# A change to a kernel

A Trainium2 kernel in raw Bass. Each change is traced through the code before it is run; then its result is given, and at the end why.

## The inputs

From the reference program:

~~~python
D_MODEL = 1024
BATCH = 1
SEQ = 256
DEPTH = 2
CHUNK = 64
N_A_LAYERS = DEPTH // 2
N_B_LAYERS = DEPTH - N_A_LAYERS
RWKV_HEAD = 64
RWKV_HEADS = D_MODEL // RWKV_HEAD
DECAY_LORA = 64
A_LORA = 64
GATE_LORA = 160
LNX_EPS = 64e-5
DA_HEAD_DIM = 64
DA_HEADS = D_MODEL // (2 * DA_HEAD_DIM)
DA_V_DIM = 2 * DA_HEAD_DIM
ROPE_DIM = DA_HEAD_DIM // 4
ROPE_THETA = 500000.0
Q_BLOCK = 128
SUBLN_EPS = 1e-5
D_FF = ((8 * D_MODEL + 3 * 256 - 1) // (3 * 256)) * 256
NORM_EPS = 1e-6
DEPTH_2 = 1
GRID_W = 64
CTX_LEN = 256
HG_DIM = 128
HG_WIDTH = D_MODEL // 2
HG_HEADS = HG_WIDTH // HG_DIM
MLP_WIDTH = D_MODEL - HG_WIDTH
MLP_HEADS = 4
MLP_DIM = MLP_WIDTH // MLP_HEADS
MLP_CHUNK = 128
SCAN_CHUNK = 32
MIX_WIDTH = HG_WIDTH + MLP_WIDTH
PROJ_WIDTH = 5 * HG_WIDTH + 2 * MLP_WIDTH
D_FF_2 = 2816
CONV_W = 3
EPS = 1e-6
_drawn_inputs = setup_inputs
def setup_inputs(seed=0):
    out = dict(first_inputs(seed))
    for name, value in second_inputs(seed + 1).items():
        if name != "x":
            out[name + "_2"] = value
    return out
def setup_inputs(seed=0):
    import zlib
    import numpy as np
    out = dict(_drawn_inputs(seed))
    spreads = {}
    factors = {'rw_w1': 3.411,
     'rw_w2': 3.428,
     'rw_lnx_w': 4.044,
     'kv_g': 3.62,
     'k_norm_g': 5.536,
     'da_q_norm_g': 5.339,
     'da_lam_q2': 3.422,
     'da_subln_g': 5.789,
     'ctx_2': 8.0,
     'c_ctx_2': 8.0,
     'b_ada_2': 3.47,
     'norm_mix_2': 2.689,
     'norm_ffn_2': 2.844,
     'hg_norm_2': 6.037,
     'sgu_norm_g_2': 4.995,
     'sgu_norm_b_2': 8.0,
     'b_spatial_2': 5.621,
     'conv_b_2': 8.0}
    for name, (base, spread) in spreads.items():
        noise = np.random.default_rng([zlib.crc32(name.encode()), seed]).standard_normal(out[name].shape)
        drawn = base * np.exp(spread * noise) if base else spread * noise
        out[name] = __import__('jax').numpy.asarray(drawn.astype(out[name].dtype))
    for name, factor in factors.items():
        out[name] = (out[name] * factor).astype(out[name].dtype)
    return out
~~~

## The kernel

This version passes the check below. Parts that the changes do not touch are left out, as marked.

~~~python
import concourse.bass as bass
from concourse import mybir
from contextlib import ExitStack
import math
import numpy as np
F32 = mybir.dt.float32
F32R = mybir.dt.float32r
I32 = mybir.dt.int32
ALU = mybir.AluOpType
ACT = mybir.ActivationFunctionType
AXX = mybir.AxisListType.X
P = 128
D = 1024
KT = D // P
S = 256
TT = S // P
CH = 64
FF = 2816
FT = FF // P
# ... lines 20 to 22 left out
DECAY_SCALE = math.exp(-0.5)
LAM_INIT = 0.8 - 0.6 * math.exp(-0.3 * 1)
# ... lines 25 to 33 stand in the diff
        ("norm_ffn", 8), ("norm_final", 8), ("k_norm", 1), ("q_norm", 1), ("subln", 1), ("hg_norm", 4),
        ("conv_b", FT), ("conv_w", 9 * FT), ("b_ada", 48), ("c", 16)]
# ... lines 36 to 38 left out
def offsets(table):
    at, out = 0, {}
    for name, n in table:
        out[name] = (at, n)
        at += n
    return out, at
# ... lines 45 to 47 left out
W_AT, N_WIDE = offsets([("lora1", 1), ("lora2", 1), ("k", 2), ("r", 2), ("v", 2), ("o", 2), ("gu0", 11), ("kv", 4), ("aq", 2),
                        ("awo", 2), ("gu1", 11), ("ada", 12), ("in", 7), ("mo", 2), ("gu2", 11)])
IN_ORDER = (0, 1, 3, 2, 4, 5, 6)
IN_TOKENS = (3, 6)
# ... lines 52 to 66 stand in the diff
    wide("av", 2, "kv", 2)
    wide("ctx", 3, "in")
# ... lines 69 to 83 stand in the diff
        sbuf_at = [(nc.sbuf_base + 63) // 64 * 64]
        def sb(name, shape, dt=F32):
            place_of[name] = sbuf_at[0]
            sbuf_at[0] += (math.prod(shape[1:]) * 4 + 63) // 64 * 64
            return nc.alloc_sbuf_tensor_at(name, shape, dt, offset=place_of[name])
        def rounded(name, of, shape):
            return nc.alloc_sbuf_tensor_at(name, shape, F32R, offset=place_of[of])
        sems = {}
        def sem(name):
# ... lines 93 to 100 stand in the diff
        buf = [sb(f"buf{i}", [P, KT, S]) for i in range(12)]
# ... lines 102 to 108 stand in the diff
            return col[:, COL_AT[name][0] + i:COL_AT[name][0] + i + n]
        def const(name, i=0, n=P):
            return con[:, CON_AT[name][0] + i:CON_AT[name][0] + i + n]
        def flat(t):
            return t[:, :, :].rearrange("p a b -> p (a b)")
        def piece(t, j):
            return flat(t)[:, 512 * j:512 * (j + 1)]
# ... lines 116 to 123 left out
        def place(key):
            b = len(order) % NBANK
            jobs[key] = (b, uses[b])
            uses[b] += 1
            order.append(key)
# ... lines 129 to 159 left out
        for cb in range(KT):
# ... lines 161 to 195 left out
        place(("norm", 1))
        for c in range(11):
            plan_gu(0, c)
# ... lines 199 to 207 stand in the diff
        for j in range(4):
            place(("aksum", j))
        plan_tokens("av", 0, [("av", 0), ("av", 1)])
# ... lines 211 to 213 left out
        plan_tokens("av", 1, [("av", 2), ("av", 3)])
        for j in range(4):
            place(("aqrot", j))
        for h in range(8):
            place(("s", h, 0))
            place(("s", h, 1))
            if h % 2 == 0 and h < 6:
                plan_tokens("ctx", h // 2, [("ctx", h // 2, 0), ("ctx", h // 2, 1)])
# ... lines 222 to 272 left out
        place(("norm", 7))
        full = [sem(f"bank_full{b}") for b in range(NBANK)]
        free = [sem(f"bank_free{b}") for b in range(NBANK)]
        slot_full = [sem(f"slot_full{r}") for r in range(RING)]
        def bank_of(key):
            return banks[jobs[key][0]]
        def wait_full(eng, key):
            b, use = jobs[key]
            eng.wait_ge(full[b], use + 1)
# ... lines 282 to 284 left out
        def wait_unit(eng, u):
            end = unit_end[u]
            if end[0] == "unit_used":
# ... lines 288 to 311 stand in the diff
            def go(self, ins):
                self.n += 1
                ins.then_inc(self.sem, 1)
            def settle(self):
                self.eng.wait_ge(self.sem, self.n)
            def step(self, ins):
                self.go(ins)
                self.settle()
# ... lines 320 to 341 left out
        ROWS_X, GRID = S // 64, 64
# ... lines 343 to 348 stand in the diff
        v_t, y_t = buf[7], buf[3]
# ... lines 350 to 390 left out
        ada = tiny[:, 0:96].rearrange("p (e c) -> p e c", c=2)
# ... lines 392 to 405 left out
        ISS = CH ** -0.5
# ... lines 407 to 429 stand in the diff
                sp.wait_ge(sem("out_done"), 16 * KT)
            @block.tensor
            def _(pe):
                mm = nc.tensor.matmul
# ... lines 434 to 438 left out
                def close(ins, key):
                    ins.then_inc(full[jobs[key][0]], 1)
                def arrived(stage, i, half):
                    u = UNIT_NO[(stage, i, half)]
                    pe.wait_ge(sem("unit_low"), u + 1)
                    return unit_views(u)[1:]
# ... lines 445 to 453 left out
                def norm(n):
# ... lines 455 to 500 left out
                def down_proj(n):
                    for cb in range(KT):
                        bank = open_bank(("dn", n, cb))
                        for half in range(2):
                            w = arrived(f"dn{n}", cb, half)
                            for k in range(FT // 2):
                                f = FT // 2 * half + k
                                if cb == 0:
                                    pe.wait_ge(sem("act_ready"), FT * n + f + 1)
                                last = split_mm(bank[:, 0:S], [z[:, k, :] for z in w], (act_low(f), act_high(f)), f == 0, f == FT - 1)
                            if half:
                                close(last, ("dn", n, cb))
# ... lines 513 to 515 left out
                norm(0)
                wl0, wl1 = arrived("lora1", 0, 0), arrived("lora1", 0, 1)
                for i, (c0, m, src) in enumerate([(0, 64, 0), (64, 64, 1), (128, 128, 2), (256, 32, 2)]):
                    bank = open_bank(("l1", i))
                    for kt in range(KT):
                        wait_part(f"mix{src}", kt)
# ... lines 522 to 544 stand in the diff
                project("r", "mix4")
                for c in range(2):
                    tokens("v", c, [("v", 2 * c), ("v", 2 * c + 1)], "mix5", c == 0)
                for name, src in (("bt", b_t), ("kt", k_t)):
                    pe.wait_ge(sem("tilde_ready"), 2 if name == "bt" else 3)
                    for j in range(2):
                        bank = open_bank((name, j))
                        for i in range(4):
                            last = nc.tensor.transpose(bank[:, i * P:(i + 1) * P], src[:, 4 * j + i, 0:P], ident)
                        close(last, (name, j))
                pe.wait_ge(sem("tilde_ready"), 4)
                for pair in PAIRS:
# ... lines 557 to 586 left out
                    for l in range(1, LEV):
                        for g in pair:
# ... lines 589 to 592 left out
                            for j in range(4):
                                s_ = slice(j * P, (j + 1) * P)
                                last = mm(bank[:, s_], nm[:, s_], xt[:, s_], start=True, stop=True)
                            close(last, ("y", g, l))
                        for g in pair:
# ... lines 598 to 604 left out
                            for j in range(4):
                                s_ = slice(j * P, (j + 1) * P)
                                last = mm(bank[:, s_], x[:, s_], y[:, s_], start=True, stop=True)
                            close(last, ("dxt", g, l))
                        if l < LEV - 1:
                            for g in pair:
                                nm, x, xt, y = (work[:, g % 2, i, :] for i in range(4))
                                bank = open_bank(("dx", g, l))
                                for j in range(4):
                                    s_ = slice(j * P, (j + 1) * P)
                                    last = mm(bank[:, s_], y[:, s_], x[:, s_], start=True, stop=True)
                                close(last, ("dx", g, l))
                    for what in ("q0", "sa0", "st", "q1", "sa1", "yt"):
                        for g in pair:
# ... lines 619 to 650 left out
                            else:
                                for hd in range(2):
                                    o = hd * CH
                                    for c in range(2):
                                        dst = bank[o:o + CH, c * P:(c + 1) * P]
                                        mm(dst, (sa0, sa1)[c][:, o:o + CH], sc[:, 2 * c + hd, P:2 * P], start=True, stop=False)
                                        last = mm(dst, v_tokf[:, c, g * P + o:g * P + o + CH], sc[:, 2 * c + hd, 3 * P:4 * P],
                                                  start=False, stop=c == 0)
                                        if c:
                                            last = mm(dst, st[:, o:o + CH], r_t[:, g, P:S], start=False, stop=True)
                            close(last, key)
# ... lines 662 to 664 left out
                sums_over("yvar", const("head_sum"), y_sq, lambda j: pe.wait_ge(sem("y_sq"), j + 1))
# ... lines 666 to 672 stand in the diff
                            last = mm(bank[:, 2 * i + which:2 * i + which + 1], ada_acc(c)[:, which, i * P:(i + 1) * P], one_col,
                                      start=True, stop=True)
                    close(last, ("ada", c))
                for c in range(11):
                    gate_up(0, c)
# ... lines 678 to 686 stand in the diff
                sums_over("aksum", const("head_sum"), k_sq, lambda j: pe.wait_ge(sem("head_sq"), 1))
                tokens("av", 0, [("av", 0), ("av", 1)], "hkv", False)
                sums_over("akrot", const("rope_swap"), ak_t, lambda j: pe.wait_ge(sem("head_normed"), 1))
                sums_over("aqsum", const("head_sum"), q_sq, lambda j: pe.wait_ge(sem("head_sq"), 2))
                tokens("av", 1, [("av", 2), ("av", 3)], "hkv", False)
                sums_over("aqrot", const("rope_swap"), aq_t, lambda j: pe.wait_ge(sem("head_normed"), 2))
                def values(h):
# ... lines 694 to 698 left out
                    close(last, ("pt", h))
# ... lines 700 to 704 left out
                for i in range(4):
                    wait_freed(pe, ("av", i))
# ... lines 707 to 811 left out
                for j in range(2):
                    pe.wait_ge(sem("go_sq"), j + 1)
                    bank = open_bank(("gsum", j))
                    close(mm(bank[:, :], const("ones"), o_sq[:, 2 * j:2 * j + 2, :].rearrange("p a b -> p (a b)"), start=True, stop=True),
                          ("gsum", j))
                project("mo", "mix")
                norm(6)
# ... lines 819 to 821 left out
                norm(7)
            @block.scalar
            def _(eng):
# ... lines 825 to 827 left out
                def release(ins, key):
                    ins.then_inc(free[jobs[key][0]], 1)
# ... lines 830 to 843 stand in the diff
                        act_(piece(high_of(name), j), piece(value_of(name), j), ACT.Copy).then_inc(sem("part_high"), 1)
                def norm(n, src):
                    act_(flat(NORM_SQ[n]), flat(src), ACT.Square).then_inc(sem("norm_sq"), 1)
                    wait_freed(eng, ("norm", n))
# ... lines 848 to 853 left out
                def tokens_out(stage, c, keys, dst):
                    ahead(stage, c, 0)
# ... lines 856 to 859 left out
                def rsqrt_piece(key, dst, n, eps):
                    wait_full(eng, key)
                    ins = act_(dst, bank_of(key)[:, :], ACT.Ln, scale=1.0 / n, bias=eps)
# ... lines 863 to 865 left out
                def gate_high(n, f):
                    eng.wait_ge(sem("act_raw"), FT * n + f + 1)
                    act_(act_high(f), act_value(f), ACT.Copy).then_inc(sem("act_high"), 1)
                def ffn(n, between=lambda c: None):
                    for f in range(FT):
                        key = ("gu", n, f)
                        wait_full(eng, key)
                        if f >= 4:
                            eng.wait_ge(sem("act_raw"), FT * n + f - 3)
# ... lines 875 to 877 left out
                        if f % 2:
                            between(f // 2)
                def down(n):
                    for cb in range(KT):
                        for half in range(2):
                            ahead(f"dn{n}", cb, half)
                    for cb in range(KT):
                        wait_freed(eng, ("dn", n, cb))
                eng.dma_start(resid[:, :, :], x_t).then_inc(sem("x_in"), 16)
# ... lines 887 to 895 stand in the diff
                    m, f = [(64, ACT.Tanh), (64, ACT.Copy), (128, ACT.Sigmoid), (32, ACT.Sigmoid)][i]
                    wait_full(eng, ("l1", i))
                    release(act_(lora[0:m, i, :], bank_of(("l1", i))[0:m, 0:S], f), ("l1", i))
                lora_in(0)
                lora_in(1)
# ... lines 901 to 907 stand in the diff
                    key = ("l2", cb)
                    wait_full(eng, key)
                    own.go(act_(w_t[:, cb, :], bank_of(key)[:, 0:S], ACT.Sigmoid, bias=pcol("w0", cb)))
                    release(act_(a_t[:, cb, :], bank_of(key)[:, S:2 * S], ACT.Sigmoid, bias=pcol("a0", cb)), key)
                proj_out("k", k_t)
                eng.wait_ge(sem("kk_ready"), 1)
                act_(flat(buf[1]), flat(kk_t), ACT.Square).then_inc(sem("kk_sq"), 1)
                parts("mix5")
                for j in range(4):
                    wait_full(eng, ("r", j))
                    if j == 0:
                        for i in range(4):
                            wait_full(eng, ("l2g", i))
                    release(act_(piece(r_t, j), bank_of(("r", j))[:, :], ACT.Copy), ("r", j))
                    ahead("r", j // 2, j % 2)
                    if j == 0:
                        eng.wait_ge(sem("kk_floor"), 4)
                        act_(flat(buf[1]), flat(buf[1]), ACT.Sqrt).then_inc(sem("kk_root"), 1)
                tokens_out("v", 0, [("v", 0), ("v", 1)], lambda t: v_tokf[:, t, 0:512])
                eng.wait_ge(sem("cum_ready"), 1)
                act_(flat(w_t), flat(w_t), ACT.Exp, scale=-DECAY_SCALE).then_inc(sem("decay_a"), 1)
# ... lines 929 to 941 left out
                for pair in PAIRS:
# ... lines 943 to 947 left out
                    for what in ("q0", "sa0", "q1", "sa1", "yt"):
                        for g in pair:
                            key = (what, g)
                            wait_full(eng, key)
                            if what == "yt":
                                dst, src = y_t[:, g, :], bank_of(key)[:, 0:S]
                            else:
                                i = {"q0": 0, "sa0": 1, "q1": 3}.get(what)
                                dst = work[:, g % 2, 3, 0:P] if i is None else work[:, g % 2, 0, i * P:(i + 1) * P]
                                src = bank_of(key)[:, 0:P]
# ... lines 958 to 970 left out
                norm(1, resid)
                parts("ffn0")
                eng.dma_start(ctx_r[:, :, :], ctx_t).then_inc(sem("ctx_in"), 16)
# ... lines 974 to 979 stand in the diff
                norm(3, resid)
# ... lines 981 to 985 left out
                act_(flat(k_sq), flat(ak_t), ACT.Square).then_inc(sem("head_sq"), 1)
# ... lines 987 to 991 left out
                act_(flat(q_sq), flat(aq_t), ACT.Square).then_inc(sem("head_sq"), 1)
                tokens_out("av", 0, [("av", 0), ("av", 1)], lambda t: av_tok[:, t, 0:512])
# ... lines 994 to 1024 left out
                def context_gates(c):
                    if c == 1:
                        for d in range(2):
                            for t in range(TT):
                                wait_freed(eng, ("ctx", d, t))
# ... lines 1030 to 1139 left out
            def _(pool):
# ... lines 1141 to 1145 left out
                for pair in PAIRS:
                    for l in range(LEV):
                        for g in pair:
# ... lines 1149 to 1154 left out
                            elif l == 1:
                                wait_full(pool, ("nt", g))
                                pool.wait_ge(sem("x_ready"), g + 1)
                            else:
# ... lines 1159 to 1164 stand in the diff
                    b = 1 << l
                    pool.wait_ge(sem("wgt_exp"), 2 * l + 2)
# ... lines 1167 to 1169 left out
                    own.step(add(sl, sl, pr[:, :, b - 1:b].to_broadcast([P, n, b]), ALU.add))
                    own.go(add(pr, pr, pl[:, :, b - 1:b].to_broadcast([P, n, b]), ALU.add))
                    pl, pr = halves(pre_t, 1, b)
                    sl, sr = halves(suf_t, 1, b)
                    own.step(add(pr, pr, sl[:, :, 0:1].to_broadcast([P, n, b]), ALU.add))
                    add(sl, sl, sr[:, :, 0:1].to_broadcast([P, n, b]), ALU.add).then_inc(sem("sums_ready"), 1)
# ... lines 1176 to 1180 left out
            def _(eng):
# ... lines 1182 to 1184 left out
                def release(ins, key):
                    ins.then_inc(free[jobs[key][0]], 1)
                def split_to(n):
                    while done[0] < min(n, len(UNITS)):
                        u = done[0]
                        eng.wait_ge(sem("unit_high"), u + 1)
                        raw, low, hi = unit_views(u)
# ... lines 1192 to 1198 stand in the diff
                def lows(name):
                    for j in range(4):
                        low_piece(name, j)
                def emit(ins, kt):
                    if kt % 2:
                        ins.then_inc(sem("part_raw"), 1)
                    else:
                        own.go(ins)
                def norm_root(n):
                    wait_full(eng, ("norm", n))
                    release(v.tensor_scalar(rstd[:, :], bank_of(("norm", n))[:, 0:S], 1.0 / D, NORM_EPS, ALU.mult, ALU.add), ("norm", n))
                    eng.wait_ge(sem("norm_root"), n + 1)
                    own.step(v.reciprocal(rstd[:, :], rstd[:, :]))
                def norm_apply(src, name, gain_col):
# ... lines 1213 to 1222 left out
                def down_resid(n, add):
# ... lines 1224 to 1229 left out
                    for cb in range(KT):
                        wait_freed(eng, ("dn", n, cb))
                def plain_add(cb, bank):
                    return v.tensor_tensor(resid[:, cb, :], resid[:, cb, :], bank, ALU.add)
                def gated(n, f, cols):
                    key = ("gu", n, f)
                    eng.wait_ge(sem("gate"), FT * n + f + 1)
                    v.tensor_tensor(act_value(f), gate_tmp(f), bank_of(key)[:, cols], ALU.mult).then_inc(sem("act_raw"), 1)
                def act_low_part(n, f):
                    key = ("gu", n, f)
                    eng.wait_ge(sem("act_high"), FT * n + f + 1)
                    v.tensor_tensor(act_low(f), act_value(f), act_high(f).bitcast(F32), ALU.subtract).then_inc(sem("act_ready"), 1)
                    eng.sem_inc(free[jobs[key][0]], 1)
                def ffn(n, gname, between=lambda c: None):
# ... lines 1244 to 1246 left out
                    for f in range(FT):
                        ahead(f"gu{n}", f // 2, f % 2)
# ... lines 1249 to 1256 stand in the diff
                for ap, value in ((one_col, 1.0), (eps_norm, NORM_EPS), (eps_lnx, LNX_EPS), (eps_sub, SUBLN_EPS)):
                    own.go(v.memset(ap, value))
                own.go(v.tensor_scalar(one_minus_ka, pcol("k_a", 0, 8), -1.0, 1.0, ALU.mult, ALU.add))
# ... lines 1260 to 1262 left out
                own.settle()
                own.go(v.tensor_tensor(hh_t[:, :, 1:S], h_t[:, :, 0:S - 1], h_t[:, :, 1:S], ALU.subtract))
                own.step(v.tensor_scalar(hh_t[:, :, 0:1], h_t[:, :, 0:1], -1.0, None, ALU.mult))
                def mix(m):
                    if m >= 2:
                        wait_full(eng, last_mix[m - 2])
                    for kt in range(KT):
# ... lines 1270 to 1283 stand in the diff
                for j in range(4):
                    key = ("l2g", j)
                    wait_full(eng, key)
                    release(v.tensor_copy(piece(g_t, j), bank_of(key)[:, :]), key)
                for cb in range(KT):
                    wait_freed(eng, ("l2", cb))
                eng.wait_ge(sem("scan_mask"), 1)
                own.step(v.tensor_tensor_scan(cum_t, grow_t, flat(w_t), 0.0, ALU.mult, ALU.add))
# ... lines 1292 to 1300 left out
                v.tensor_tensor(flat(w_t), cum_t, flat(w_t), ALU.subtract).then_inc(sem("cum_ready"), 1)
# ... lines 1302 to 1308 left out
                for kt in range(KT):
                    ins = v.tensor_scalar(kk_t[:, kt, :], k_t[:, kt, :], pcol("k_k", kt), None, ALU.mult)
                    own.go(ins) if kt < KT - 1 else ins.then_inc(sem("kk_ready"), 1)
# ... lines 1312 to 1324 left out
                v.tensor_tensor(flat(kk_t), flat(kk_t), flat(buf[1]), ALU.mult).then_inc(sem("kk_unit"), 1)
# ... lines 1326 to 1341 left out
                v.scalar_tensor_tensor(flat(kk_t), flat(kk_t), -1.0, flat(w_t), ALU.mult, ALU.mult).then_inc(sem("tilde_ready"), 1)
                eng.wait_ge(sem("decay_bk"), 1)
                v.tensor_tensor(flat(b_t), flat(b_t), cum_t, ALU.mult).then_inc(sem("tilde_ready"), 1)
                eng.wait_ge(sem("bonus_in"), 8)
                v.tensor_tensor(flat(k_t), flat(k_t), cum_t, ALU.mult).then_inc(sem("tilde_ready"), 1)
                ahead("v", 1, 0)
                eng.wait_ge(sem("decay_r"), 1)
                v.tensor_tensor(flat(r_t), flat(r_t), grow_t, ALU.mult).then_inc(sem("tilde_ready"), 1)
# ... lines 1350 to 1352 left out
                for pair in PAIRS:
# ... lines 1354 to 1360 left out
                    for g in pair:
                        nm, x, xt, y = (work[:, g % 2, i, :].rearrange("p (j n) -> p j n", j=4) for i in range(4))
                        eng.wait_ge(sem(f"nm_ready{g % 2}"), LEV * (g // 2) + 1)
                        v.tensor_tensor(x, nm, spread(ident, [P, 4, P]), ALU.add).then_inc(sem("x_ready"), 1)
# ... lines 1365 to 1401 left out
                for j in range(4):
# ... lines 1403 to 1406 left out
                    own.settle()
                    for kt in two:
                        own.go(v.scalar_tensor_tensor(y_t[:, kt, :], y_t[:, kt, :], pcol("lnx_b", kt), a_t[:, kt, :], ALU.add, ALU.add))
                    own.settle()
                    v.tensor_tensor(piece(y_t, j), piece(y_t, j), piece(g_t, j), ALU.mult).then_inc(sem("part_raw"), 1)
                    if j:
# ... lines 1413 to 1441 stand in the diff
                    n = 2 if c < 4 else 1
                    release(v.tensor_tensor(ada[:, 4 * c:4 * c + 4, 0:n], bank_of(key)[:, 0:8].rearrange("p (e c) -> p e c", c=2)[:, :, 0:n],
                                            pcol("b_ada", 4 * c, 4).unsqueeze(2).to_broadcast([P, 4, n]), ALU.add), key)
                def gain_of(i, which, part, g):
                    own.step(v.scalar_tensor_tensor(gain[:, 8 * i:8 * i + 8].unsqueeze(2), ada[:, 8 * part:8 * part + 8, which:which + 1], 1.0,
                                                    pcol(g, 0, 8).unsqueeze(2), ALU.add, ALU.mult))
                def modulated(src, name, i, which, part):
                    for kt in range(KT):
                        own.go(v.scalar_tensor_tensor(value_of(name)[:, kt, :], src[:, kt, :], gain[:, 8 * i + kt:8 * i + kt + 1], rstd[:, :],
                                                      ALU.mult, ALU.mult))
                    for kt in range(KT):
                        if kt == 0:
# ... lines 1454 to 1472 stand in the diff
                norm_root(3)
# ... lines 1474 to 1480 left out
                v.tensor_reduce(lam_t, lam_tmp, AXX, ALU.add).then_inc(sem("lam_in"), 1)
# ... lines 1482 to 1491 left out
                def rope(i):
# ... lines 1493 to 1501 left out
                    v.tensor_tensor(flat(z), flat(z), flat(turn_t), ALU.add).then_inc(sem("roped"), 1)
# ... lines 1503 to 1543 left out
                for h in range(8):
# ... lines 1545 to 1547 left out
                    if h % 2 == 0 and h < 6:
                        ahead("ctx", h // 2, 0)
                    if h >= 2:
                        attend_out(h - 2)
                    if h % 2 == 0 and h < 6:
                        ahead("ctx", h // 2, 1)
# ... lines 1554 to 1556 left out
                for j in range(4):
# ... lines 1558 to 1560 left out
                    if j:
# ... lines 1562 to 1568 stand in the diff
                                wait_freed(eng, ("ctx", d, t))
                                wait_full(eng, ("ctx", 2, t))
                        v.scalar_tensor_tensor(c_log, cf, -1.0, cf, ALU.mult, ALU.max).then_inc(sem("gate_abs"), 1)
                    if c == 2:
                        eng.wait_ge(sem("gate_log1p"), 1)
                        eng.wait_ge(sem("gate_k"), 1)
                        v.scalar_tensor_tensor(cf, cf, 0.0, c_log, ALU.min, ALU.subtract).then_inc(sem("ctx_log"), 1)
                    if c == 6:
                        for d in range(2):
                            for t in range(TT):
                                wait_freed(eng, ("csum", d, t))
                        v.tensor_tensor(ck, ck, cf, ALU.mult).then_inc(sem("ctx_k"), 1)
                ffn(1, "g_ffn1", side1)
# ... lines 1582 to 1605 left out
                v.tensor_tensor(qd_t[:, 0:4, :], k_x[:, 0:4, :], k_x[:, 4:8, :], ALU.add).then_inc(sem("diag_ready"), 1)
                q_v = lambda b: q_x.rearrange("p h (n r b) -> p (h n) r b", r=2, b=b)
                def level_weights(l):
                    b = 1 << l
                    eng.wait_ge(sem("wgt_exp"), 2 * l + 2)
                    for d in range(2):
# ... lines 1612 to 1615 left out
                        ins = v.tensor_tensor(wr, wr, right, ALU.mult)
                        own.go(ins) if d == 0 else ins.then_inc(sem("wgt_ready"), 1)
# ... lines 1618 to 1660 left out
                v.tensor_scalar(bna[:, :, 1:2], bna[:, :, 1:2], NORM_EPS, None, ALU.add).then_inc(sem("vv_var"), 1)
# ... lines 1662 to 1669 left out
                v.tensor_tensor(vv_x, vv_x, spread(prow("sgu_b"), [P, TT, 512]), ALU.add).then_inc(sem("vv_ready"), 1)
                for j in range(2):
                    key = ("z", j)
                    wait_full(eng, key)
                    for i in range(2):
                        h = 2 * j + i
                        dst = mix_t[:, HG + h, :].rearrange("p (t n) -> p t n", t=TT)
                        ins = v.tensor_tensor(dst, bank_of(key)[:, i * S:(i + 1) * S].rearrange("p (t n) -> p t n", t=TT),
# ... lines 1678 to 1692 left out
                for j in range(4):
# ... lines 1694 to 1696 left out
                    for i in range(2):
                        kt = 2 * j + i
                        ins = v.scalar_tensor_tensor(resid[:, kt, :], bank_of(key)[:, i * S:(i + 1) * S], ada[:, 16 + kt, 0:1], resid[:, kt, :],
# ... lines 1700 to 1706 left out
                for f in range(FT):
                    ahead("gu2", f // 2, f % 2)
                    acc = gate_tmp(f).rearrange("p (r c) -> p r c", c=GRID)
                    eng.wait_ge(sem("grid_in"), f + 1)
                    for n, (i, j) in enumerate(TAPS):
# ... lines 1712 to 1715 left out
                        else:
                            ins = v.scalar_tensor_tensor(acc, view, tap, acc, ALU.mult, ALU.add)
                            own.step(ins) if n < 8 else ins.then_inc(sem("conv_done"), 1)
# ... lines 1719 to 1741 left out
    rope, half = CH // 4, CH // 8
# ... lines 1743 to 1772 left out
def layout(x):
    g = {k: np.asarray(v) for k, v in x.items()}
    lora1 = np.zeros((1, P, CHUNK), np.float32)
    l1 = np.concatenate([g["rw_w1"][0], g["rw_a1"][0], g["rw_g1"][0]], 1)
    lora1[0, :, 0:KT * 288] = l1.reshape(KT, P, 288).transpose(1, 0, 2).reshape(P, -1)
    lora2 = np.zeros((1, P, 4, D), np.float32)
    lora2[0, 0:64, 0], lora2[0, 0:64, 1] = g["rw_w2"][0], g["rw_a2"][0]
    lora2[0, :, 2], lora2[0, 0:32, 3] = g["rw_g2"][0][0:P], g["rw_g2"][0][P:]
    wide = [lora1, lora2.reshape(1, P, CHUNK)]
# ... lines 1782 to 1785 left out
    down = [down_chunks(g["ffn_w_down"][0]), down_chunks(g["ffn_w_down"][1]), down_chunks(g["w_down_2"][0])]
# ... lines 1787 to 1814 left out
~~~

## The check

Each version is built for the chip and then run in the instruction-level simulator with its race detector on. The run must end, and the outputs must be finite and agree with the reference within bounds. A version can fail by a data race, a semaphore race, a deadlock, NaN or inf, wrong values, a read of memory that it has not written, or a refusal by the build. The simulator fills memory that was never written with NaN and refuses most reads of bytes that still belong to an earlier tile. The race detector takes semaphore waits and drains, with what follows from them, as order. Queue order serves between TensorE's matmuls and transposes, except in the row-tile case below; on another engine it does not order a compute instruction's write after an earlier compute instruction's read, whatever the distance. It also counts as data races, when nothing orders them, two engines on one PSUM bank and 32-partition quadrant, reads included; two matmuls from different row tiles of one tiling mode into one bank and quadrant; and two Pool instructions in which different Q7 cores both read or both write the same 16 partitions, the cores being counted from each operand's start partition. A wait on an engine's compute instruction covers its earlier compute instructions. Most reads of SBUF or PSUM bytes last written under another tensor's name are refused, padding included.

## Change 1, to the kernel above

~~~diff
--- before.py
+++ after.py
@@ -25,9 +25,10 @@
 NORM_EPS = 1e-6
 LNX_EPS = 64e-5
 SUBLN_EPS = 1e-5
-RING = 3
 CHUNK = KT * 512
 HALF = CHUNK // 2
+RING = 5
+HIGHS = 3
 NBANK = 8
 COLS = [("g_mix0", 8), ("g_mix1", 8), ("g_ffn0", 8), ("g_ffn1", 8), ("mu", 48), ("w0", 8), ("a0", 8),
         ("k_k", 8), ("k_a", 8), ("r_k", 8), ("lnx_w", 8), ("lnx_b", 8), ("kv_g", 8), ("norm_mix", 8),
@@ -52,15 +53,11 @@
 def stream():
     out = []
     def wide(stage, n, name=None, first=0):
-        out.extend((stage, i, "wide", W_AT[name or stage][0] + first + i) for i in range(n))
+        out.extend((stage, i, half, "wide", W_AT[name or stage][0] + first + i) for i in range(n) for half in range(2))
     def down(n):
-        out.extend((f"dn{n}", i, "down", KT * n + i) for i in range(KT))
-    for stage, n in (("lora1", 1), ("lora2", 1), ("k", 2), ("r", 2), ("v", 2), ("o", 2)):
+        out.extend((f"dn{n}", i, half, "down", KT * n + i) for i in range(KT) for half in range(2))
+    for stage, n in (("lora1", 1), ("k", 2), ("r", 2), ("v", 2), ("o", 2), ("gu0", 11)):
         wide(stage, n)
-    for i in range(12):
-        if i < 11:
-            out.append(("gu0", i, "wide", W_AT["gu0"][0] + i))
-        out.append(("ada", i, "wide", W_AT["ada"][0] + i))
     down(0)
     wide("ak", 2, "kv")
     wide("aq", 2)
@@ -69,15 +66,22 @@
     wide("awo", 2)
     wide("gu1", 11)
     down(1)
-    out.extend(("in", i, "wide", W_AT["in"][0] + c) for i, c in enumerate(IN_ORDER))
+    out.extend(("in", i, half, "wide", W_AT["in"][0] + c) for i, c in enumerate(IN_ORDER) for half in range(2))
     wide("mo", 2)
     wide("gu2", 11)
     down(2)
     return out
-CHUNKS = stream()
-CHUNK_NO = {(stage, i): n for n, (stage, i, _, _) in enumerate(CHUNKS)}
-UNITS = [(n, half) for n, c in enumerate(CHUNKS) if c[0] not in ("lora2", "ada") for half in range(2)]
-UNIT_NO = {(CHUNKS[n][0], CHUNKS[n][1], half): u for u, (n, half) in enumerate(UNITS)}
+UNITS = stream()
+UNIT_NO = {unit[:3]: u for u, unit in enumerate(UNITS)}
+N_ADA = W_AT["ada"][1]
+def unit_shape(stage, i):
+    if stage == "lora1":
+        return KT // 2, 288
+    if stage[:2] == "dn":
+        return FT // 2, P
+    if stage in ("v", "av", "ctx") or (stage == "in" and i in IN_TOKENS):
+        return KT // 2, 512
+    return KT, S
 def build(nc, wide, down, x_t, ctx_t, cols, cons, rows, w_sp, out):
     with ExitStack() as ctx:
         place_of = {}
@@ -93,8 +97,8 @@
             if name not in sems:
                 sems[name] = ctx.enter_context(nc.semaphore(name))
             return sems[name]
-        ring = sb("ring", [P, RING, CHUNK])
-        high = sb("high", [P, 2, HALF], F32R)
+        ring = sb("ring", [P, RING, HALF])
+        high = sb("high", [P, HIGHS, HALF], F32R)
         resid = sb("resid", [P, KT, S])
         col = sb("col", [P, NCOL])
         con = sb("con", [P, NCON])
@@ -102,7 +106,7 @@
         rstd = sb("rstd", [P, S])
         tiny = sb("tiny", [P, 640])
         work = sb("work", [P, 2, 4, 512])
-        ring_r = rounded("ring_r", "ring", [P, RING, CHUNK])
+        ring_r = rounded("ring_r", "ring", [P, RING, HALF])
         part = [rounded(f"part{i}", f"buf{i}", [P, KT, S]) for i in range(12)]
         banks = [ctx.enter_context(nc.psum_tensor(f"bank{i}", [P, 512], F32)) for i in range(NBANK)]
         def pcol(name, i=0, n=1):
@@ -199,9 +203,9 @@
             if c >= 1:
                 place(("ada", c - 1))
         place(("ada", 10))
+        place(("ada", 11))
         place(("norm", 2))
         plan_down(0)
-        place(("ada", 11))
         place(("norm", 3))
         plan_proj("ak")
         plan_proj("aq")
@@ -288,24 +292,11 @@
                 eng.wait_ge(sem("unit_used"), end[1])
             else:
                 wait_full(eng, end)
-        def wait_slot(eng, n):
-            eng.wait_ge(slot_full[n % RING], 16 * (n // RING + 1))
-        KT_HALVES = ("lora1", "v", "av", "ctx")
+        def wait_slot(eng, u):
+            eng.wait_ge(slot_full[u % RING], 16 * (u // RING + 1))
         def unit_views(u):
-            n, half = UNITS[u]
-            stage, i = CHUNKS[n][:2]
-            hi = high[:, u % 2, :]
-            if stage == "lora1":
-                w, n_cols = 4 * 288, 288
-            elif stage[:2] == "dn":
-                w, n_cols = FT // 2 * P, P
-            elif stage in KT_HALVES or (stage == "in" and i in IN_TOKENS):
-                w, n_cols = HALF, 512
-            else:
-                slots = [t[:, n % RING, :].rearrange("p (k n) -> p k n", k=KT)[:, :, S * half:S * (half + 1)] for t in (ring, ring_r)]
-                return *slots, hi.rearrange("p (k n) -> p k n", k=KT)
-            slots = [t[:, n % RING, w * half:w * (half + 1)] for t in (ring, ring_r)] + [hi[:, 0:w]]
-            return [t.rearrange("p (k n) -> p k n", n=n_cols) for t in slots]
+            k, n = unit_shape(*UNITS[u][:2])
+            return [t[:, 0:k * n].rearrange("p (k n) -> p k n", n=n) for t in (ring[:, u % RING], ring_r[:, u % RING], high[:, u % HIGHS])]
         class Lane:
             def __init__(self, eng, name):
                 self.eng, self.sem, self.n = eng, sem(name), 0
@@ -343,6 +334,7 @@
         h_t, hh_t = buf[0], buf[1]
         k_t, r_t, a_t, w_t, g_t, v_tok = buf[4], buf[5], buf[6], buf[7], buf[8], buf[9]
         lora = buf[5]
+        lora_out = [buf[9], buf[4]]
         kk_t, b_t = buf[0], buf[1]
         grow_t, cum_t = (work[:, i, :, :].rearrange("p a b -> p (a b)") for i in range(2))
         bk_tok = flat(buf[2])
@@ -407,23 +399,21 @@
         HG_SCALE = float(P) ** -0.5
         def ada_acc(c):
             return work[:, c % 2, 0:2, :]
+        def ada_w(half):
+            return buf[9 + half][:, :, :].rearrange("p (k a) n -> p k (a n)", k=KT // 2)
         with nc.Block() as block:
             @block.sync
             def _(sp):
                 sp.dma_start(con[:, :], cons).then_inc(sem("con_in"), 16)
-                for n, (stage, i, which, at) in enumerate(CHUNKS):
-                    if n >= RING:
-                        before, k = CHUNKS[n - RING][:2]
-                        if before == "ada":
-                            sp.wait_ge(sem("ada_read"), k + 1)
-                        elif before == "lora2":
-                            wait_full(sp, ("l2g", 3))
-                        else:
-                            wait_unit(sp, UNIT_NO[(before, k, 1)])
-                    if which == "wide":
-                        sp.dma_start(ring[:, n % RING, :], wide[at]).then_inc(slot_full[n % RING], 16)
+                for u, (stage, i, half, which, at) in enumerate(UNITS):
+                    if u >= RING:
+                        wait_unit(sp, u - RING)
+                    k, n = unit_shape(stage, i)
+                    if n == S:
+                        src = wide[at].rearrange("p (k n) -> p k n", k=KT)[:, :, n * half:n * (half + 1)]
                     else:
-                        sp.dma_start(ring[:, n % RING, 0:FT * P], down[at]).then_inc(slot_full[n % RING], 16)
+                        src = (wide if which == "wide" else down)[at][:, k * n * half:k * n * (half + 1)].rearrange("p (k n) -> p k n", n=n)
+                    sp.dma_start(unit_views(u)[0], src).then_inc(slot_full[u % RING], 16)
                 for t in range(KT):
                     sp.wait_ge(sem("out_ready"), t + 1)
                     sp.dma_start(out[:, t, :], resid[:, t, :]).then_inc(sem("out_done"), 16)
@@ -522,23 +512,22 @@
                         w = (wl0, wl1)[kt // 4]
                         last = split_mm(bank[0:m, 0:S], [z[:, kt % 4, c0:c0 + m] for z in w], tile_of(f"mix{src}", kt), kt == 0, kt == KT - 1)
                     close(last, ("l1", i))
-                n = CHUNK_NO[("lora2", 0)]
-                wait_slot(pe, n)
-                w = ring[:, n % RING, :].rearrange("p (k n) -> p k n", k=4)
+                w = [lora_out[i // 2][:, 4 * (i % 2):4 * (i % 2) + 4, :].rearrange("p a b -> p (a b)") for i in range(4)]
+                pe.wait_ge(sem("lora2_in"), 32)
                 wait_freed(pe, ("l1", 0))
                 wait_freed(pe, ("l1", 1))
                 for cb in range(KT):
                     bank = open_bank(("l2", cb))
-                    mm(bank[:, 0:S], w[0:64, 0, cb * P:(cb + 1) * P], lora[0:64, 0, :], start=True, stop=True)
-                    close(mm(bank[:, S:2 * S], w[0:64, 1, cb * P:(cb + 1) * P], lora[0:64, 1, :], start=True, stop=True), ("l2", cb))
+                    mm(bank[:, 0:S], w[0][0:64, cb * P:(cb + 1) * P], lora[0:64, 0, :], start=True, stop=True)
+                    close(mm(bank[:, S:2 * S], w[1][0:64, cb * P:(cb + 1) * P], lora[0:64, 1, :], start=True, stop=True), ("l2", cb))
                 wait_freed(pe, ("l1", 2))
                 wait_freed(pe, ("l1", 3))
                 for j in range(4):
                     bank = open_bank(("l2g", j))
                     for half in range(2):
                         cb = 2 * j + half
-                        mm(bank[:, half * S:(half + 1) * S], w[:, 2, cb * P:(cb + 1) * P], lora[:, 2, :], start=True, stop=False)
-                        last = mm(bank[:, half * S:(half + 1) * S], w[0:32, 3, cb * P:(cb + 1) * P], lora[0:32, 3, :], start=False, stop=True)
+                        mm(bank[:, half * S:(half + 1) * S], w[2][:, cb * P:(cb + 1) * P], lora[:, 2, :], start=True, stop=False)
+                        last = mm(bank[:, half * S:(half + 1) * S], w[3][0:32, cb * P:(cb + 1) * P], lora[0:32, 3, :], start=False, stop=True)
                     close(last, ("l2g", j))
                 project("k", "mix3")
                 sums_over("kksum", const("head_sum"), buf[1], lambda j: pe.wait_ge(sem("kk_sq"), 1))
@@ -666,7 +655,7 @@
                 project("o", "y")
                 norm(1)
                 def ada_sum(c):
-                    pe.wait_ge(sem("ada_read"), c + 1)
+                    pe.wait_ge(sem("ada_read"), 2 * c + 2)
                     bank = open_bank(("ada", c))
                     for i in range(4):
                         for which in range(2 if c < 4 else 1):
@@ -678,9 +667,9 @@
                     if c >= 1:
                         ada_sum(c - 1)
                 ada_sum(10)
+                ada_sum(11)
                 norm(2)
                 down_proj(0)
-                ada_sum(11)
                 norm(3)
                 project("ak", "hkv")
                 project("aq", "hq")
@@ -830,14 +819,14 @@
                 def split_to(n):
                     while done[0] < min(n, len(UNITS)):
                         u = done[0]
-                        wait_slot(eng, UNITS[u][0])
-                        if u >= 2:
-                            wait_unit(eng, u - 2)
+                        wait_slot(eng, u)
+                        if u >= HIGHS:
+                            wait_unit(eng, u - HIGHS)
                         raw, _, hi = unit_views(u)
                         act_(hi, raw, ACT.Copy).then_inc(sem("unit_high"), 1)
                         done[0] += 1
                 def ahead(stage, i, half):
-                    split_to(UNIT_NO[(stage, i, half)] + 3)
+                    split_to(UNIT_NO[(stage, i, half)] + HIGHS + 1)
                 def parts(name):
                     for j in range(4):
                         eng.wait_ge(sem("part_raw"), part_value(name, j))
@@ -887,9 +876,12 @@
                 eng.dma_start(col[:, :], cols).then_inc(sem("col_in"), 16)
                 eng.dma_start(prow("lam"), rows[0:1, 1536:NROW].partition_broadcast(P)).then_inc(sem("lam_rows_in"), 16)
                 eng.wait_ge(sem("x_in"), 16)
+                lora2 = [wide[W_AT["lora2"][0]][:, HALF * i:HALF * (i + 1)] for i in range(2)]
+                eng.dma_start(flat(lora_out[0]), lora2[0]).then_inc(sem("lora2_in"), 16)
                 norm(0, resid)
+                eng.dma_start(flat(lora_out[1]), lora2[1]).then_inc(sem("lora2_in"), 16)
                 eng.wait_ge(sem("col_in"), 16)
-                split_to(2)
+                split_to(HIGHS)
                 parts("mix0")
                 parts("mix1")
                 def lora_in(i):
@@ -901,7 +893,7 @@
                 parts("mix2")
                 lora_in(2)
                 lora_in(3)
-                split_to(4)
+                split_to(HIGHS + 2)
                 parts("mix3")
                 parts("mix4")
                 for cb in range(KT):
@@ -974,6 +966,7 @@
                 act_(silu_c, pcol("c", 0, 16).rearrange("p (k c) -> p k c", c=2), ACT.Silu).then_inc(sem("silu_c"), 1)
                 ffn(0)
                 eng.wait_ge(sem("ctx_in"), 16)
+                eng.wait_ge(sem("ada_read"), 2 * N_ADA)
                 norm(2, ctx_r)
                 parts("hc")
                 down(0)
@@ -1159,6 +1152,13 @@
                                 wait_full(pool, ("y", g, l - 1))
                             nc.gpsimd.tensor_tensor(nm, scores[g % 2][:, :, 0:P], spread(const("right_left", l * P), [P, 4, P]),
                                                     ALU.mult).then_inc(sem(f"nm_ready{g % 2}"), 1)
+                wait_full(pool, ("norm", 1))
+                for n in range(2 * N_ADA):
+                    c, half = n // 2, n % 2
+                    if c >= 1:
+                        pool.wait_ge(sem("ada_read"), n - 1)
+                    pool.dma_start(ada_w(half), wide[W_AT["ada"][0] + c][:, HALF * half:HALF * (half + 1)].rearrange("p (k n) -> p k n", n=512))\
+                        .then_inc(sem(f"ada_in{half}"), 16)
                 add = nc.gpsimd.tensor_tensor
                 pool.wait_ge(sem("sums_ready"), 1)
                 for l in range(LEV + 1):
@@ -1192,7 +1192,7 @@
                         v.tensor_tensor(low, raw, hi.bitcast(F32), ALU.subtract).then_inc(sem("unit_low"), 1)
                         done[0] += 1
                 def ahead(stage, i, half):
-                    split_to(UNIT_NO[(stage, i, half)] + 3)
+                    split_to(UNIT_NO[(stage, i, half)] + HIGHS + 1)
                 def low_piece(name, j):
                     eng.wait_ge(sem("part_high"), part_value(name, j))
                     v.tensor_tensor(piece(low_of(name), j), piece(value_of(name), j), piece(high_of(name), j).bitcast(F32), ALU.subtract).then_inc(sem("part_low"), 1)
@@ -1249,8 +1249,7 @@
                         gated(n, f, slice(S, 2 * S))
                         if f >= 1:
                             act_low_part(n, f - 1)
-                        if f % 2:
-                            between(f // 2)
+                        between(f)
                     act_low_part(n, FT - 1)
                 eng.wait_ge(sem("col_in"), 16)
                 eng.wait_ge(sem("con_in"), 16)
@@ -1270,14 +1269,14 @@
                         emit(v.scalar_tensor_tensor(value_of(f"mix{m}")[:, kt, :], hh_t[:, kt, :], pcol("mu", 8 * mix_of[m] + kt), h_t[:, kt, :],
                                                     ALU.mult, ALU.add), kt)
                 mix(0)
-                split_to(2)
+                split_to(HIGHS)
                 mix(1)
                 lows("mix0")
                 lows("mix1")
                 mix(2)
                 lows("mix2")
                 mix(3)
-                split_to(4)
+                split_to(HIGHS + 2)
                 lows("mix3")
                 mix(4)
                 lows("mix4")
@@ -1413,29 +1412,29 @@
                         low_piece("y", j - 1)
                 low_piece("y", 3)
                 add_resid("o")
-                def modulation(c):
-                    n = CHUNK_NO[("ada", c)]
-                    wait_slot(eng, n)
-                    if c == 0:
+                def modulation(n):
+                    c, half = n // 2, n % 2
+                    eng.wait_ge(sem(f"ada_in{half}"), 16 * (c + 1))
+                    if n == 0:
                         eng.wait_ge(sem("silu_c"), 1)
-                    if c >= 2:
+                    if c >= 2 and not half:
                         wait_full(eng, ("ada", c - 2))
-                    w = ring[:, n % RING, :].rearrange("p (k n) -> p k n", k=KT)
                     acc = ada_acc(c)
                     both = range(2 if c < 4 else 1)
-                    for kt in range(KT):
+                    for k in range(KT // 2):
+                        kt = KT // 2 * half + k
                         for which in both:
                             s_ = silu_c[:, kt, which:which + 1]
                             if kt == 0:
-                                ins = v.tensor_scalar(acc[:, which, :], w[:, kt, :], s_, None, ALU.mult)
+                                ins = v.tensor_scalar(acc[:, which, :], ada_w(half)[:, k, :], s_, None, ALU.mult)
                             else:
-                                ins = v.scalar_tensor_tensor(acc[:, which, :], w[:, kt, :], s_, acc[:, which, :], ALU.mult, ALU.add)
-                            if kt == KT - 1 and which == both[-1]:
+                                ins = v.scalar_tensor_tensor(acc[:, which, :], ada_w(half)[:, k, :], s_, acc[:, which, :], ALU.mult, ALU.add)
+                            if k == KT // 2 - 1 and which == both[-1]:
                                 ins.then_inc(sem("ada_read"), 1)
+                                eng.wait_ge(sem("ada_read"), n + 1)
                             else:
                                 own.go(ins)
-                        if kt < KT - 1:
-                            own.settle()
+                        own.settle()
                 def modulation_out(c):
                     key = ("ada", c)
                     wait_full(eng, key)
@@ -1454,19 +1453,19 @@
                             own.settle()
                         emit(v.tensor_scalar(value_of(name)[:, kt, :], value_of(name)[:, kt, :], ada[:, 8 * part + kt, which:which + 1], None, ALU.add), kt)
                     lows(name)
-                def side0(c):
-                    modulation(c)
-                    if c >= 2:
-                        modulation_out(c - 2)
+                def side0(f):
+                    for n in ([f] if f < 20 else [2 * f - 20, 2 * f - 19]):
+                        modulation(n)
+                    if f % 2 and f >= 5:
+                        modulation_out(f // 2 - 2)
                 ffn(0, "g_ffn0", side0)
                 modulation_out(9)
                 modulation_out(10)
-                modulation(11)
+                modulation_out(11)
                 gain_of(2, 1, 1, "norm_mix")
                 norm_root(2)
                 modulated(ctx_r, "hc", 2, 1, 0)
                 down_resid(0, plain_add)
-                modulation_out(11)
                 wait_freed(eng, ("ada", 11))
                 gain_of(0, 0, 1, "norm_mix")
                 gain_of(1, 0, 4, "norm_ffn")
@@ -1562,7 +1561,8 @@
                         low_piece("ao", j - 1)
                 low_piece("ao", 3)
                 add_resid("awo")
-                def side1(c):
+                def side1(f):
+                    c = f // 2 if f % 2 else -1
                     if c == 0:
                         for d in range(2):
                             for t in range(TT):
~~~

### Trace

1. Hunks in order.
 - Constants: RING 3→5, new HIGHS=3.
 - `stream()`: 4-tuple entries become half-chunk units `(stage, i, half, which, at)`; lora2 and ada leave the ring. `unit_shape` is new.
 - Allocation: ring [P,5,HALF], high [P,3,HALF], ring_r to match.
 - Bank plan: ("ada",11) moves before ("norm",2).
 - `wait_slot`, `unit_views`: indexed by unit.
 - `lora_out` = buf[9], buf[4]; `ada_w(half)` = buf[9+half].
 - SP: one DMA per unit, waiting on unit u-5.
 - PE: lora2 read from `lora_out` after lora2_in; ada_sum waits `2 * c + 2`; ada_sum(11) moves up.
 - ACT: split depth HIGHS; two lora2 DMAs; a wait on ada_read before norm(2).
 - Pool: 24 ada DMAs on ada_in0/1.
 - DVE: split depth, `between(f)` for every f, half-chunk modulation, side0, side1, modulation_out(11) moved.

2. Space. Ring was 3·4096·4 = 49152 bytes and is 5·2048·4 = 40960. High was 16384 and is 24576. Both sums are 65536, and all sizes are multiples of 64, so later tensors keep their offsets.

3. Does each unit's DMA carry what the old views showed?
 - Default stages: k=8, n=256, source columns 256·half of each 512. This equals the old strided slot, now packed.
 - lora1: 4·288 = 1152 columns per half, from 1152·half; `layout` packs KT·288 columns kt-major, so half 1 begins at kt 4.
 - Down: 11·128 = 1408 of 2816.
 - Token stages: 4·512 = 2048.
 
 Only `n == S` takes the strided source, and 288, 128 and 512 are not 256. Readers use the same k·n, so no unwritten tail is read.

4. Ring and high reuse, by hand. u=0..4 go to slots 0..4 with no wait. u=5 (slot 0) runs after `wait_unit(sp, 0)`; ACT waits slot_full0 ≥ 16, then ≥ 32. One DMA per slot semaphore is in flight, because its predecessor was consumed first. For high, u=3 reuses index 0 after `wait_unit(eng, u - HIGHS)`, that is unit 0. The chain ACT high, DVE low (reads raw and hi), PE `unit_low` puts all earlier readers before that end. DVE still writes ring_r over ring before PE reads ring_r, so the names agree.

5. Can the deeper lookahead deadlock? `ahead(U)` now splits to U+3, whose wait is on unit U; formerly it split to U+2 and waited on U. The farthest dependency is unchanged. The DMA of U+3 needs only U-2. At the start, split_to(3) needs no unit; split_to(5) splits units 3 and 4, waiting on lora1's two halves, and stands after `lora_in(3)` on ACT. DVE reaches it after lows("mix2"), which PE needs for ("l1",3). No cycle.

6. Lora2. Is its layout right? [P,4,D] is cut at 2048: rows 0,1 go to buf[9] and rows 2,3 to buf[4]. `lora_out[i // 2][:, 4 * (i % 2):...]` gives 4·256 = 1024 columns for row i. Two DMAs share lora2_in, but `pe.wait_ge(sem("lora2_in"), 32)` needs the full count of both. Writes and reads are both under the buf names, and the matmul operands are F32 in SBUF with equal partition ranges.

7. Who else touches buf[9] and buf[4] in that window? k_t is buf[4], written after project("k"), which follows l2g on PE; v_tok is buf[9], written after full("v"). Both ACT writes follow PE completions later than the lora2 reads. The second DMA follows `norm(0, resid)`, whose `wait_freed` means the squares have been consumed, so buf[4] is clear if the squares lie there. The mix and NORM_SQ placements are left out; no printed line places them in these two.

8. Ada DMA on Pool. n=0,1 run after full("norm",1). By then PE has finished project("o"), and norm 1's squares follow DVE's residual adds. v_tok, and whatever of y remained, is consumed. For n=2, wait ada_read ≥ 1: modulation(0), reader of half 0, is finished. For n=23, ≥ 22: modulation(21) is finished. ada_in{half} reaches 16(c+1) with one DMA in flight per half, so no mixed increments meet the wait. The view `p (k a) n -> p k (a n)` merges contiguous rows to [P,4,512], the source's shape. Whether ffn0's operands, activations or ctx_r use buf[9] or buf[10] is on unprinted lines.

9. Modulation arithmetic. n=0: kt 0..3, first overwrites acc; n=1: kt 4..7 accumulates. `own.settle()` follows every k, and the last instruction is covered by `eng.wait_ge(sem("ada_read"), n + 1)`. For c≥2, half 0 waits full("ada", c-2) before acc is overwritten. At n=4 (f=4), ada_sum(0) precedes gate_up(0,2) on PE and needs ada_read ≥ 2, given at f=1. silu_c is issued before ACT's ffn(0), so the earlier first use at f=0 is served.

10. side0's tail. f=19 runs n=19; f=20 runs 20,21; f=21 runs 22,23: 24 in all. modulation_out at odd f: f=5→0, f=21→8; then 9, 10, 11. n=22 waits full("ada",9): ada_sum(9) follows gu 20,21 and needs ada_read ≥ 20, reached at f=19.

11. Do the banks cycle? Counting from gu0 as 0: ada c sits at 3c+4 for c up to 9, ada10 at 32, ada11 at 33, norm2 at 34. A position p reuses p-8. ada9 at 31 follows gu16, ada10 follows gu17, ada11 follows ada7, freed by modulation_out(7) at f=19; norm2 follows gu18. Down tiles after ada9 to ada11 wait for modulation_out 9 to 11, which DVE runs before norm_root(2). PE issues in exactly the planned order.

12. ACT waits for ada_read 24 before norm(2). Could DVE need ACT meanwhile? DVE's side0(21) runs after gated(21) and act_low_part(20); its other inputs come from Pool and PE. ACT's ffn(0) ends its gate work first, since nothing stands after its loop. So 24 arrives. The wait also orders DVE's last ada_w reads before ACT's later writes of those buffers; DVE's own later writes follow its wait on 24.

13. ada columns. gain_of(2) reads part 1, written by modulation_out(2) and (3), covered by later settles; ada 44..47 is covered by `wait_freed(eng, ("ada", 11))` before the later gains.

14. `side1(f)` maps odd f to f//2 and even f to -1, and the printed tests are equalities, so they fire as before. ACT's ffn still passes f//2. The removed waits (ring slot for lora2 and ada, l2g on SP) went with the removed ring entries.

15. Weighing. Nothing printed fails. The riskiest access is Pool's DMA into buf[9] and buf[10] during ffn0: `wait_full(pool, ("norm", 1))` closes it on the scan side and the 24-count wait on the later side, with unprinted placements the residual doubt. The forecast is a pass.

Verdict before the run: it passes the check (chance of passing: 80 in 100).

### Result

The version passed the check.

## Why change 1 passed

A near version deadlocked:

~~~text
DeadlockException: Deadlock detected!
simulate(): machine quiescent with 6 timeline(s) still parked — deadlock:
  Core 0: DVE waits for an instruction of its own.
  Core 0: DVE is stuck at I-13300 (EventSemaphore, just before kernel.py:1192): ada_read (Sem136) is 22 and must be >= 23. DVE I-13314 (TensorScalarPtr, kernel.py:1431) would add 1, but comes 8 instructions after this wait, on the same engine; 1 more instruction would add to it.
[cut]
~~~

From that version to this one:

~~~diff
--- before.py
+++ after.py
@@ -1455,7 +1455,6 @@
                     lows(name)
                 def side0(f):
-                    modulation(f)
-                    if f >= 20:
-                        modulation(f + 2)
+                    for n in ([f] if f < 20 else [2 * f - 20, 2 * f - 19]):
+                        modulation(n)
                     if f % 2 and f >= 5:
                         modulation_out(f // 2 - 2)
~~~

The near version broke in the tail of DVE's modulation work. `modulation(n)` ends with `eng.wait_ge(sem("ada_read"), n + 1)`, while each call adds one to `ada_read`. By this code, call n must therefore be the (n+1)th call, so the 24 half chunks must run in rising order. There are only 22 values of f, and here the last two carry two halves each. `for n in ([f] if f < 20 else [2 * f - 20, 2 * f - 19]):` gives 20, 21 at f=20 and 22, 23 at f=21.

The near version ran `modulation(f)` and then `modulation(f + 2)`. At f=20 that is 20, then 22. Calls 0 to 20 made 21 and call 22 made 22, yet call 22 waits for 23. The message says the same: `ada_read` is 22 and must be >= 23, with the next increment, I-13314, 8 instructions later on the same engine. Likely that is skipped call 21, at f=21.

The order serves two more lines. Pool's `pool.wait_ge(sem("ada_read"), n - 1)` takes the count as proof that modulation(n-2), the last reader of that half buffer, is done. PE's `2 * c + 2` takes it as both halves of chunk c summed.

The trace in hindsight. The forecast was right. Step 10 decided it: f=20 runs 20, 21 and f=21 runs 22, 23. Step 9 quoted the wait for `n + 1`, but no step joined the two by saying that the calls must run in rising order. Step 15 named Pool's DMA as the riskiest access; the near version broke in DVE's call order. Steps 7 and 8 rested on left-out placements of the norm squares, ffn0's operands and `ctx_r`; the pass settles those doubts for the checker's run, not for a chip.

To carry over. When work is cut into halves whose waits use the piece's own number against a shared count, list the calls over the last loop trips and check that call n is the (n+1)th to increment.
